# A change to a kernel

A Trainium2 kernel in raw Bass. Each change is traced through the code before it is run; then its result is given, and at the end why.

## The inputs

From the reference program:

~~~python
D_MODEL = 1024
BATCH = 1
SEQ = 512
DEPTH = 1
CHUNK = 64
QBLK = 128
A_QBLK = CHUNK
HEAD_DIM = 64
A_HEADS = 8
A_DIM = A_HEADS * HEAD_DIM
IDX_HEADS = 8
IDX_DIM = 64
TOPK_MAX = 256
B_HEADS = 8
B_DIM = B_HEADS * HEAD_DIM
C_HEADS = 4
C_HEAD_DIM = 128
C_DIM = C_HEADS * C_HEAD_DIM
N_MEM = 256
N_BRANCH = 3
D_FF = ((8 * D_MODEL // 3 + 255) // 256) * 256
REL_BUCKETS = 32
REL_MAX_DIST = 128
EPS = 1e-6
SPLIT_SIZES = (A_DIM, A_DIM, A_DIM, IDX_HEADS * IDX_DIM, IDX_DIM, IDX_HEADS,
               B_DIM, B_DIM, B_DIM, C_DIM, N_BRANCH * D_MODEL)
N_IN = sum(SPLIT_SIZES)
DEPTH_2 = 2
N_A = DEPTH_2 // 2
N_B = DEPTH_2 - N_A
PLE_DIM = 256
ROPE_THETA = 10000.0
A_HEADS_2 = 4
A_DQK = 128
A_DV = 256
A_QK = A_HEADS_2 * A_DQK
A_VW = A_HEADS_2 * A_DV
A_CONV = 4
A_CHUNK = 64
A_COLS = 2 * A_QK + 3 * A_VW + 2 * A_HEADS_2
B_KV_HEADS = 4
B_HD = 128
DILATED_GROUPS = ((128, 1), (512, 4), (2048, 16))
B_GROUPS = len(DILATED_GROUPS)
B_QW = B_GROUPS * B_KV_HEADS * B_HD
def setup_inputs(seed=0):
    out = dict(first_inputs(seed))
    for name, value in second_inputs(seed + 1).items():
        if name != "x":
            out[name + "_2"] = value
    return out
def setup_inputs(seed=0):
    import zlib
    import numpy as np
    out = dict(_drawn_inputs(seed))
    spreads = {}
    factors = {'b_gate': 8.0,
     'g_mem': 8.0,
     'g_mix_post': 3.319,
     'g_ffn_pre': 3.147,
     'g_ffn_post': 4.719,
     'hnorm_a_2': 3.598,
     'norm_kv_2': 8.0,
     'knorm_2': 8.0,
     'norm_b_2': 8.0,
     'qnorm_b_2': 8.0,
     'ple_norm_2': 7.307}
    for name, (base, spread) in spreads.items():
        noise = np.random.default_rng([zlib.crc32(name.encode()), seed]).standard_normal(out[name].shape)
        drawn = base * np.exp(spread * noise) if base else spread * noise
        out[name] = __import__('jax').numpy.asarray(drawn.astype(out[name].dtype))
    for name, factor in factors.items():
        out[name] = (out[name] * factor).astype(out[name].dtype)
    return out
~~~

## The kernel

This version passes the check below. Parts that the changes do not touch are left out, as marked.

~~~python
from contextlib import ExitStack
import math
import numpy as np
import concourse.bass as bass
from concourse import mybir
F32 = mybir.dt.float32
F32R = mybir.dt.float32r
ALU = mybir.AluOpType
ACT = mybir.ActivationFunctionType
AX_X = mybir.AxisListType.X
ds = bass.ds
P = 128
S = 512
NT = S // P
D = 1024
KD = D // P
SLAB = 2048
HALF = 512
# ... lines 19 to 28 left out
C_AQ, C_AK, C_AV, C_IQ, C_IK = 0, 512, 1024, 1536, 2048
C_BQ, C_BV, C_CQ, C_GATE = 2120, 3144, 3656, 4168
STAGES = [("mk", 2), ("mv", 2), ("cq", 2), ("ik", 1), ("iq", 2), ("aqk", 4), ("av", 2), ("bqk", 4),
# ... lines 32 to 37 left out
BASE, EV_A, EV_V, COUNT = {}, {}, {}, dict(STAGES)
# ... lines 39 to 41 left out
        BASE[name], EV_A[name], EV_V[name] = g, a, v
# ... lines 43 to 48 left out
TR = {}
# ... lines 50 to 60 left out
def transposed_bank(name, k):
    if name in SEAMS:
        first = 2 * (BASE[SEAMS[name]] % 2)
# ... lines 64 to 70 stand in the diff
for _name, _k in STAGES:
    if _name in GROUPS:
        GROUP_NO[_name] = _n
# ... lines 74 to 113 left out
IK_W = 72
# ... lines 115 to 129 left out
def over_slabs(eng, stage, body, first=0, count=None, unroll=2):
# ... lines 131 to 142 left out
def _program(nc, A, ctx):
# ... lines 144 to 154 left out
    w_hi = place("w_hi", 32, 2 * SLAB, F32R)
    w_lo = place("w_lo", 48, 2 * SLAB, F32R)
    h_hi = place("h_hi", 64, KD * S, F32R)
    h_lo = place("h_lo", 80, KD * S, F32R)
# ... lines 159 to 189 left out
    ROW = NT * D
# ... lines 191 to 206 left out
    bv = arena("bv", 64, NT * HALF)
# ... lines 208 to 210 left out
    aqkT = arena("aqkT", 32, 8 * S)
    ya_hi, ya_lo = arena("ya_hi", 32, 4 * S, F32R), arena("ya_lo", 40, 4 * S, F32R)
    av = arena("av", 58, NT * HALF)
# ... lines 214 to 221 left out
    gate = [arena(f"gate{a}", 80 + 2 * a, S) for a in range(2)]
# ... lines 223 to 230 left out
    o2, z2 = arena("o2", 33, ROW), arena("z2", 49, ROW)
# ... lines 232 to 246 left out
    q3 = [arena(f"q3{g}", 48 + 8 * g, NT * HALF) for g in range(3)]
# ... lines 248 to 257 left out
    banks = ctx.enter_context(nc.psum_tensor("banks", [P, 8, 512], F32))
# ... lines 259 to 269 left out
    hi_made, lo_made, slab_used = sem("hi_made"), sem("lo_made"), sem("slab_used")
    ev_a, ev_v = sem("emptied_by_scalar"), sem("emptied_by_vector")
# ... lines 272 to 276 left out
    chain_v, chain_a = sem("vector_chain"), sem("scalar_chain")
# ... lines 278 to 300 left out
    seam_lo, rows_made = sem("seam_slab_lo_piece"), sem("projected_rows_gained")
    first_lo = sem("first_slabs_lo")
    out_done = sem("out_done")
    def slot_of(tensor, slot, words=SLAB):
        return tensor[:, slot * SLAB:slot * SLAB + words]
    def wait_tile(eng, stage, t, c=0):
        if t < NT - 1:
            eng.wait_ge(tile_done, (NT - 1) * (GROUP_NO[stage] + c) + t + 1)
# ... lines 309 to 315 stand in the diff
                buf[:, TILE_AT[3]:TILE_AT[3] + 2 * P].rearrange("p (t c) -> p t c", t=2)]
    def squares_no(norm, t, pre):
        return SQUARES[norm] + ((3, 4, 7, 8) if pre else (1, 2, 5, 6))[t]
    weights = {n: A[n] for n in A}
    w_in = weights["w_in"]
    block = ctx.enter_context(nc.Block())
    @block.sync
    def _(sp):
        first = slot_of(raw, 0).rearrange("p (k c) -> p k c", k=KD)
# ... lines 325 to 332 left out
        def load(stage, pieces, first=0, count=None, unroll=2):
            def body(i, s, j):
                g, slot, _ = at(BASE[stage], i, s, unroll)
                if BASE[stage] + s >= 2:
                    sp.wait_ge(lo_made, g - 1)
                for dst, src in pieces(slot, s, j):
                    sp.dma_start(dst, src).then_inc(slab_in[slot], 16)
            over_slabs(sp, stage, body, first, count, unroll)
        def columns(w, c0, rows=D, width=256):
            kt = rows // P
            def pieces(slot, s, j):
                dst = slot_of(raw, slot, kt * width).rearrange("p (k c) -> p k c", k=kt)
                src = w[:, ds(c0 + width * j, width)].rearrange("(k p) c -> p k c", p=P)
                return [(dst[:, q:q + kt // 2], src[:, q:q + kt // 2]) for q in (0, kt // 2)]
            return pieces
        def load_wide(stage, w):
            per = COUNT[stage] // WIDE[stage]
            for s in range(COUNT[stage]):
                g = BASE[stage] + s
                c, row = s // per, s % per * HALF
                dst = slot_of(raw, g % 2).rearrange("p (k c) -> p k c", k=4)
                sp.wait_ge(lo_made, g - 1)
                for q in (0, 2):
                    sp.dma_start(dst[:, q:q + 2], w[row + q * P:row + (q + 2) * P, HALF * c:HALF * (c + 1)].rearrange("(k p) c -> p k c", p=P)
                                 ).then_inc(slab_in[g % 2], 16)
        def full_rows(w):
            def pieces(slot, s, j):
                return [(slot_of(raw, slot)[:, q * D:(q + 1) * D], w[ds(256 * j + q * P, P), :]) for q in range(2)]
            return pieces
        def index_pieces(slot, s, j):
            dst = slot_of(raw, slot, KD * IK_W).rearrange("p (k c) -> p k c", k=KD)
            src = w_in[:, C_IK:C_IK + IK_W].rearrange("(k p) c -> p k c", p=P)
            return [(dst[:, q:q + 4], src[:, q:q + 4]) for q in (0, 4)]
        load("mk", columns(A["w_mem_kv"], 0), 1, 1)
        for row, v in ((40, A["norm_b_2"]), (48, A["ple_norm_2"][0]), (56, A["ple_norm_2"][1]), (V_BGATE, A["b_gate"])):
            sp.dma_start(vec_rows[row:row + v.shape[0] // P, :], v.rearrange("(k p) -> k p", p=P)).then_inc(ld_vec, 16)
        for t in (0, 2):
            sp.dma_start(R3[:, t:t + 2], A["x"][t * P:(t + 2) * P, :].rearrange("(t p) d -> p t d", p=P)).then_inc(ld_x[t // 2], 16)
            if t == 0:
                load("mv", columns(A["w_mem_kv"], HALF), 0, 1)
        sp.dma_start(sq[:, P:], A["c_sq"][:, P:]).then_inc(ld_const, 16)
        load("mv", columns(A["w_mem_kv"], HALF), 1, 1)
        load("cq", columns(w_in, C_CQ))
# ... lines 376 to 384 stand in the diff
                branch, col0 = s % 3, (2 * i + s // 3) * P
                up = A[("w_up_a", "w_up_b", "w_up_c")[branch]]
                sp.wait_ge(lo_made, g - 1)
                sp.dma_start(slot_of(raw, slot, KD * P).rearrange("p (k c) -> p k c", k=KD),
                             w_in[:, ds(C_GATE + branch * D + col0, P)].rearrange("(k p) c -> p k c", p=P)).then_inc(slab_in[slot], 16)
                sp.dma_start(slot_of(raw, slot, 12 * P)[:, KD * P:].rearrange("p (k c) -> p k c", k=4),
                             up[:, ds(col0, P)].rearrange("(k p) c -> p k c", p=P)).then_inc(slab_in[slot], 16)
        load("wout", full_rows(A["w_out"]))
        def ffn_pieces(slot, s, j):
            dst = slot_of(raw, slot).rearrange("p (b k c) -> p b k c", b=2, k=KD)
            return [(dst[:, b], A["w_ffn_in"][:, ds(b * D_FF + j * P, P)].rearrange("(k p) c -> p k c", p=P)) for b in range(2)]
        load("ffn_in", ffn_pieces)
        load("ffn_out", full_rows(A["w_ffn_out"]))
        def gate_pieces(slot, s, j):
            dst = slot_of(raw, slot, KD * P).rearrange("p (k c) -> p k c", k=KD)
            return [(dst[:, :, 32 * b:32 * b + 4], A["w_in_a_2"][:, 4096 + 4 * b:4100 + 4 * b].rearrange("(k p) c -> p k c", p=P))
                    for b in range(2)]
        load("gt2", gate_pieces)
        load("qk2", columns(A["w_in_a_2"], 0))
        load_wide("v2", A["w_in_a_2"][:, 1024:2048])
        load_wide("o2", A["w_in_a_2"][:, 2048:3072])
# ... lines 406 to 415 left out
        for c in range(2):
            for t in range(NT):
                sp.wait_ge(r_cols, 8 + 4 * c + t + 1)
                sp.dma_start(A["out"][t * P:(t + 1) * P, HALF * c:HALF * (c + 1)], R3[:, t, HALF * c:HALF * (c + 1)]).then_inc(out_done, 16)
        sp.wait_ge(out_done, 128)
    @block.gpsimd
    def _(pool):
        pool.memset(half_neg[:], -0.5).then_inc(raw_init, 1)
        def split_lo(g0, g1):
            def one(g, slot):
                pool.wait_ge(hi_made, g + 1)
                pool.tensor_tensor(slot_of(w_lo, slot), slot_of(raw, slot), slot_of(w_hi, slot).bitcast(F32),
                                   ALU.subtract).then_inc(lo_made, 1)
# ... lines 429 to 438 left out
        def lo_quarter(g, quarter, piece_made=None):
# ... lines 440 to 445 left out
            if quarter == 3:
                ins.then_inc(lo_made, 1)
# ... lines 448 to 562 left out
        for step in range(16):
# ... lines 564 to 577 left out
    def _(pe):
        def mm(out, lhsT, rhs, start, stop, **kw):
            return pe.matmul(out, lhsT, rhs, start=start, stop=stop, **kw)
        def mm3(out, l_hi, l_lo, r_hi, r_lo, start, stop):
            mm(out, l_hi, r_hi, start, False)
            mm(out, l_hi, r_lo, False, False)
            return mm(out, l_lo, r_hi, False, stop)
# ... lines 585 to 606 left out
        def wait_slab(stage, i, s, j, unroll=2, whole=True):
            g, slot, _ = at(BASE[stage], i, s, unroll)
            for ev, table, share in ((ev_a, EV_A, 0), (ev_v, EV_V, 1)):
                if stage in WHOLE or SHARES.get(stage, (1, 1))[share] == 0:
                    pe.wait_ge(ev, table[stage])
                elif BASE[stage] + s >= 2:
                    pe.wait_ge(ev, table[stage] + j - 1)
            if whole:
                pe.wait_ge(lo_made, g + 1)
            return slot
        def transposed_ahead(name, rows, tok_tiles=NT, begun=False):
            def ready(k):
# ... lines 619 to 626 left out
        def slabs_after(ready, stage, body, first, count):
# ... lines 628 to 630 left out
            else:
                over_slabs(pe, stage, body, first, count)
        def in_quarters(stage, s, ready=None):
            g = BASE[stage] + s
            def both(k):
                if ready is not None:
                    ready(k)
                if k in (0, 2, 4):
                    pe.wait_ge(first_lo, 3 * g + k // 2 + 1)
                elif k == 6:
                    pe.wait_ge(lo_made, g + 1)
            return both
        def gemm_T(stage, x_hi, x_lo, kt=KD, tok=S, first=0, count=None, after=None, whole=True):
            def body(i, s, j, ready=None):
                slot = wait_slab(stage, i, s, j, whole=whole or ready is None)
                hi = slot_of(w_hi, slot).rearrange("p (k c) -> p k c", k=kt)
                lo = slot_of(w_lo, slot).rearrange("p (k c) -> p k c", k=kt)
                order = [(b, k) for b in range(2) for k in range(kt)] if tok == S else [(b, k) for k in range(kt) for b in range(2)]
                for b, k in order:
                    if b == 0 and ready is not None:
                        ready(k)
                    ins = mm3(banks[:, 2 * slot + b, 0:tok], hi[:, k, b * P:(b + 1) * P], lo[:, k, b * P:(b + 1) * P],
# ... lines 653 to 659 stand in the diff
                pe.wait_ge(lo_made, g + 1)
                hi, lo = (slot_of(w, g % 2).rearrange("p (k c) -> p k c", k=4) for w in (w_hi, w_lo))
                if s and between is not None:
                    between()
# ... lines 664 to 670 stand in the diff
                        ins = mm3(banks[:, 4 * half + t, :], x_hi[:, at_], x_lo[:, at_], hi[:, k % 4, :], lo[:, k % 4, :], k == 0, k == kt - 1)
                    if s == per - 1 and t < NT - 1:
                        ins.then_inc(tile_done, 1)
                    if after_tile is not None and (s, t) in after_tile:
                        after_tile[s, t]()
                ins.then_inc(slab_used, 1)
        def wait_emptied(a, v):
            pe.wait_ge(ev_a, a)
            pe.wait_ge(ev_v, v)
        def gemm_rows(stage, x_hi, x_lo, kt=KD, tok=S, width=256, first=0, count=None, after=None, between=None, whole=True, begun=0):
            def body(i, s, j, ready=None):
                slot = wait_slab(stage, i, s, j, whole=whole or ready is None)
                hi = slot_of(w_hi, slot, kt * width).rearrange("p (k c) -> p k c", k=kt)
                lo = slot_of(w_lo, slot, kt * width).rearrange("p (k c) -> p k c", k=kt)
                tiles = tok // P
                order = [(t, k) for t in range(tiles) for k in range(kt)] if tok == S else [(t, k) for k in range(kt) for t in range(tiles)]
                for t, k in order[begun:]:
                    b, c = divmod(t, tiles // 2)
                    if between is not None and (t, k) == (1, 0):
                        between()
                    at_ = slice(k * tok + t * P, k * tok + (t + 1) * P)
                    if t == 0 and ready is not None:
                        ready(k)
                    ins = mm3(banks[:, 2 * slot + b, c * width:(c + 1) * width], x_hi[:, at_], x_lo[:, at_],
                              hi[:, k, :], lo[:, k, :], k == 0, k == kt - 1)
                ins.then_inc(slab_used, 1)
            slabs_after(after, stage, body, first, count)
# ... lines 698 to 727 left out
        gemm_T("cq", h_hi, h_lo, whole=False, after=in_quarters("cq", 0, lambda k: pe.wait_ge(t_lo, TR["x"] + k + 1)))
# ... lines 729 to 739 left out
        def products_beside(beside, step):
            for stage, s, b, k in in_step(beside, step):
# ... lines 742 to 747 left out
                if in_pieces and b == 0 and k == 6:
                    pe.wait_ge(lo_made, BASE["iq"] + 1)
                hi, lo = (slot_of(w, slot).rearrange("p (k c) -> p k c", k=KD) for w in (w_hi, w_lo))
                ins = mm3(banks[:, 2 * slot + b, :], hi[:, k, b * P:(b + 1) * P], lo[:, k, b * P:(b + 1) * P],
                          h_hi[:, k * S:(k + 1) * S], h_lo[:, k * S:(k + 1) * S], k == 0, k == KD - 1)
                if (b, k) == (1, KD - 1):
                    ins.then_inc(slab_used, 1)
        slot = wait_slab("ik", 0, 0, 0)
        hi, lo = (slot_of(w, slot, KD * IK_W).rearrange("p (k c) -> p k c", k=KD) for w in (w_hi, w_lo))
# ... lines 757 to 759 left out
        ins.then_inc(slab_used, 1)
        pe.wait_ge(t_lo, TR["ffnA"])
        pe.wait_ge(ev_a, EV_A["ik"])
        pe.wait_ge(ev_v, EV_V["ik"])
        U_C, U_A, U_D = 0, 16, 48
        for step in range(16 + LAG_OUT):
# ... lines 766 to 772 left out
            if step >= LAG_OUT:
# ... lines 774 to 780 left out
                for m in range(2):
                    ins = mm(banks[:, 7, t * P:(t + 1) * P], mv[:, m * HALF + h * P:m * HALF + (h + 1) * P],
                             probT[(U_C + u) % 2][:, m * P:(m + 1) * P], m == 0, m == 1)
                ins.then_inc(at_out, 1)
            if step == 1:
                pe.wait_ge(ev_v, EV_V["ik"] + 1)
# ... lines 787 to 789 left out
            for j, pair, t in score_pairs(step):
                pe.wait_ge(ev_a, EV_A["iq"] + 1 + pair // 2)
                pe.wait_ge(ev_v, EV_V["iq"] + 1 + pair // 2)
# ... lines 793 to 797 left out
                       ikT[rows, 0:(t + 1) * P], True, True).then_inc(x_mm, 1)
            if step == 13:
                pe.wait_ge(x_relu, 12)
# ... lines 801 to 809 stand in the diff
                w = (t + 1) * P
                mm(banks[:, 4 + m % 2, 0:w], aqkT[rows, (h // 2) * S + t * P:(h // 2) * S + (t + 1) * P],
                   aqkT[rows, (4 + h // 2) * S:(4 + h // 2) * S + w], True, True).then_inc(at_log, 1)
        def pair_outputs(n):
            pe.wait_ge(at_trc, U_A + n + 2)
            if n == 0:
                pe.wait_ge(ev_a, EV_A["bqk"])
                pe.wait_ge(ev_v, EV_V["bqk"])
# ... lines 818 to 820 left out
            for kt in range(t + 1):
                for b in range(2):
                    h = 2 * pair + b
                    ins = mm(banks[64 * b:64 * b + 64, 7, t * P:(t + 1) * P], av[:, kt * HALF + h * 64:kt * HALF + (h + 1) * 64],
                             probT[b][:, kt * P:(kt + 1) * P], kt == 0, kt == t, skip_group_check=True)
# ... lines 826 to 840 stand in the diff
            if step > LAG_OUT and step % 2 == 1:
                pair_outputs(step - LAG_OUT - 1)
            products_beside(BESIDE_A, step)
        def gate_weights(slot):
            return (slot_of(w, slot, 12 * P).rearrange("p (k c) -> p k c", k=12) for w in (w_hi, w_lo))
        def gate_logits(slot, first, stop):
            hi, lo = gate_weights(slot)
            for k in range(first, stop):
                mm3(banks[:, 2 * slot, :], hi[:, k], lo[:, k], h_hi[:, k * S:(k + 1) * S], h_lo[:, k * S:(k + 1) * S], k == 0, k == KD - 1)
        def gate_slab(i, s, up_free=None, begun=0):
            slot = wait_slab("gate", i, s, s + 6 * i, 6)
            hi, lo = gate_weights(slot)
            gate_logits(slot, begun, KD)
            if up_free is not None:
                up_free()
            for k in range(4):
                ins = mm3(banks[:, 2 * slot + 1, :], hi[:, KD + k], lo[:, KD + k], y_hi[s % 3][:, k * S:(k + 1) * S],
                          y_lo[s % 3][:, k * S:(k + 1) * S], k == 0, k == 3)
            ins.then_inc(slab_used, 1)
# ... lines 860 to 873 left out
        def stick_pair(p):
# ... lines 875 to 877 left out
            for kt in range(NT):
                for b in range(2):
                    h = 2 * p + b
                    ins = mm(banks[64 * b:64 * b + 64, p % 2, kt * P:], bv[:, kt * HALF + h * 64:kt * HALF + (h + 1) * 64],
                             stick_a[h % 4][:, TILE_AT[kt]:TILE_AT[kt] + TILE_N[kt]], kt == 0, kt == NT - 1, skip_group_check=True)
# ... lines 883 to 903 stand in the diff
                pe.wait_ge(sums_made, 1)
            if step == 8:
                pe.wait_ge(st_a, 14)
                gate_logits(wait_slab("gate", 0, 0, 0, 6), 0, 2)
            if step <= 8:
# ... lines 909 to 914 left out
                if step == 8:
                    gate_logits(BASE["gate"] % 2, 2, 3)
# ... lines 917 to 921 left out
            if step == 8:
                gate_slab(0, 0, begun=3)
# ... lines 924 to 930 left out
        def gemm_whole(stage, x_hi, x_lo, ready=None, ahead_of_last=None):
# ... lines 932 to 937 left out
            for s, products in turns:
                slot = (BASE[stage] + s) % 2
                pe.wait_ge(lo_made, BASE[stage] + s + 1)
                hi, lo = (slot_of(w, slot).rearrange("p (q d) -> p q d", q=2) for w in (w_hi, w_lo))
                for q, t in products:
# ... lines 943 to 947 left out
                    if n == 1 and q == 0:
                        pe.wait_ge(ev_v, EV_V[stage] - 6 + 2 * t)
                    elif s == 0 and (q, t) == (0, 0):
                        wait_emptied(EV_A[stage], EV_V[stage])
                    at_ = slice(k * S + t * P, k * S + (t + 1) * P)
# ... lines 953 to 958 left out
                if s == 0 or t == NT - 1:
                    ins.then_inc(slab_used, 1)
        def pieces_in(stage, s, first_piece, at_products):
            def ready(b, k):
                if (b, k) in at_products:
# ... lines 964 to 966 left out
                    else:
                        pe.wait_ge(lo_made, BASE[stage] + s + 1)
            return ready
        def by_halves(name, slabs):
            for half, t0 in (("A", 0), ("B", 2)):
                if half == "B":
                    pe.wait_ge(t_lo, TR[name + half])
                transposes(name + half, rows_of(xs), 4, tok_tiles=t0 + 2, first_tile=t0)
                c = slice(t0 * P, (t0 + 2) * P)
                for n, (bank, blocks, weights_of, made) in enumerate(slabs):
                    for b, k in [(b, k) for k0 in (0, 4) for b in range(blocks) for k in range(k0, k0 + 4)]:
                        if n == 0 and b == 0:
                            pe.wait_ge(t_lo, TR[name + half] + k + 1)
# ... lines 980 to 983 left out
                        at_ = slice(k * S + c.start, k * S + c.stop)
                        ins = mm3(banks[:, bank + b, c], weights_of(w_hi, b, k), weights_of(w_lo, b, k), h_hi[:, at_], h_lo[:, at_],
                                  k == 0, k == KD - 1)
                    if half == "B":
                        ins.then_inc(slab_used, 1)
# ... lines 989 to 991 left out
        def body_ffn(i, s, j, ready=None):
            slot = wait_slab("ffn_in", i, s, j, whole=ready is None)
            for b in range(2):
                hi, lo = (slot_of(w, slot).rearrange("p (b k c) -> p b k c", b=2, k=KD) for w in (w_hi, w_lo))
# ... lines 996 to 1034 left out
        gemm_wide("z2", 1, h_hi, h_lo, 1, after_tile={(0, 0): gate_columns, (1, 2): lambda: head_logits(0)})
        for step in range(1, 4 + 1):
# ... lines 1037 to 1064 left out
        def gated_addition(g_name, gate_stage, plain_stage, p_hi, p_lo, between=None):
# ... lines 1066 to 1090 left out
        gemm_wide("kv3", 0, hk_hi, hk_lo, 0, ready=lambda k: pe.wait_ge(t_lo, TR["kv3"] + k + 1),
                  bank_free=lambda t: pe.wait_ge(t_lo, TR["kv3"] + t + 1), after_tile={(0, 2): columns_1})
        gemm_wide("kv3", 1, hk_hi, hk_lo, 1, between=normalised_0, after_tile={(1, 1): normalised_1})
        def rope_transposes(group):
            half = (group + 1) % 2
# ... lines 1096 to 1152 left out
        for step in range(16 + LAG_OUT):
# ... lines 1154 to 1186 left out
    def _(act):
# ... lines 1188 to 1199 left out
        def split_hi(i, stage, s, unroll=2):
            if BASE[stage] + s + 1 >= SLABS:
                return
            g, slot, turn = at(BASE[stage], i, s + 1, unroll)
            words = {BASE["ik"]: KD * IK_W, BASE["gt2"]: KD * P}.get(BASE[stage] + s + 1, SLAB)
            act.wait_ge(slab_in[slot], 32 * (turn + 1))
            if BASE[stage] + s + 1 >= 2:
                act.wait_ge(slab_used, g - 1)
            act.activation(slot_of(w_hi, slot, words), slot_of(raw, slot, words), ACT.Copy).then_inc(hi_made, 1)
        def each_slab(stage, empty, first=0, count=None, unroll=2, split_first=True):
            def body(i, s, j, split=True):
                if split:
                    split_hi(i, stage, s, unroll)
                g, slot, _ = at(BASE[stage], i, s, unroll)
                if empty is not None:
                    act.wait_ge(slab_used, g + 1)
                    empty(i, s, j, slot)
            if split_first:
                over_slabs(act, stage, body, first, count, unroll)
            else:
                body(0, 0, 0, False)
                over_slabs(act, stage, body, 1, (COUNT[stage] if count is None else count) - 1, unroll)
        def to_T(dst, tok=S, scale=1.0, shift=0):
            def empty(i, s, j, slot):
                act.activation(dst[:, ds((2 * j + shift) * tok, tok)], banks[:, 2 * slot, 0:tok], ACT.Copy, scale=scale).then_inc(ev_a, 1)
            return empty
        def to_rows(dst, width, tiles=NT):
            rows = dst[:].rearrange("p (t d) -> p t d", d=width)
            def empty(i, s, j, slot, scale=1.0):
                act.activation(rows[:, 0:tiles // 2, ds(256 * j, 256)],
                               banks[:, 2 * slot, 0:128 * tiles].rearrange("p (t c) -> p t c", c=256), ACT.Copy, scale=scale).then_inc(ev_a, 1)
            return empty
        def sigmoid_T(dst):
            def empty(i, s, j, slot):
                act.activation(dst[:, ds(2 * j * S, 2 * S)], flat[:, 1024 * slot:1024 * slot + 1024], ACT.Sigmoid).then_inc(ev_a, 1)
            return empty
        def sigmoid_rows(dst):
            rows = dst[:].rearrange("p (t d) -> p t d", d=D)
            def empty(i, s, j, slot):
                act.activation(rows[:, :, ds(256 * j, 256)], flat[:, 1024 * slot:1024 * slot + 1024].rearrange("p (t c) -> p t c", c=256),
                               ACT.Sigmoid).then_inc(ev_a, 1)
# ... lines 1241 to 1251 left out
        def split_group(stage, c, split_first=True):
            per = COUNT[stage] // WIDE[stage]
            for s in range(per * c, per * (c + 1)):
                if s or split_first:
                    split_hi(0, stage, s)
# ... lines 1257 to 1262 left out
        def half_hi(name, gain, first, tiles):
            c = slice(0, 256) if name[-1] == "A" else slice(256, 512)
            for k in range(first, tiles):
                act.wait_ge(t_done, TR[name] + k + 1)
                act.activation(h_hi[:, k * S + c.start:k * S + c.stop], banks[:, transposed_bank(name, k), c], ACT.Copy,
                               scale=col[:, gain + k:gain + k + 1]).then_inc(t_hi, 1)
        def transposed_hi(name, tiles, gain, dst, tok=S, first=0):
            for k in range(first, tiles):
                n = TR[name] + k
                act.wait_ge(t_done, n + 1)
                scale = 1.0 if gain is None else col[:, gain + k:gain + k + 1]
# ... lines 1274 to 1278 left out
        def copy_probs(u, dst, n, tr=None):
# ... lines 1280 to 1282 left out
            act.activation(dst[:, 0:n], banks[:, 6, 0:n], ACT.Copy).then_inc(at_trc, 1)
        U_C, U_A, U_D = 0, 16, 48
        def first_halves(stage, s):
            g = BASE[stage] + s
            at_ = (g % 2) * SLAB
            if g >= 2:
                act.wait_ge(slab_used, g - 1)
# ... lines 1290 to 1293 left out
            act.activation(w_hi[:, at_:at_ + SLAB // 2], raw[:, at_:at_ + SLAB // 2], ACT.Copy).then_inc(first_half_hi, 1)
            if g:
                act.activation(w_hi[:, at_ + SLAB // 2:at_ + SLAB], raw[:, at_ + SLAB // 2:at_ + SLAB], ACT.Copy).then_inc(hi_made, 1)
# ... lines 1297 to 1300 left out
        act.activation(w_hi[:, SLAB // 2:SLAB], raw[:, SLAB // 2:SLAB], ACT.Copy).then_inc(hi_made, 1)
# ... lines 1302 to 1312 left out
        act.wait_ge(slab_used, BASE["mk"] + 2)
# ... lines 1314 to 1318 left out
        act.wait_ge(slab_used, BASE["mv"] + 1)
# ... lines 1320 to 1326 left out
        act.wait_ge(slab_used, BASE["mv"] + 2)
# ... lines 1328 to 1334 left out
        def beside(slabs, step, empty):
            for stage, s in slabs_finished(slabs, step):
                act.wait_ge(slab_used, BASE[stage] + s + 1)
# ... lines 1338 to 1340 left out
        def index_keys(i, s, j, slot):
            act.activation(ikT[0:64, :], banks[0:64, 2 * slot, :], ACT.Copy)
            act.activation(ikT[64:128, :], banks[0:64, 2 * slot, :], ACT.Copy).then_inc(ev_a, 1)
        def index_relus(step):
            for j, pair, t in score_pairs(step):
# ... lines 1346 to 1348 left out
                for b in range(2):
                    at_ = 2 * (j % 2) + b
                    act.activation(relu[:, at_ * S:at_ * S + (t + 1) * P], banks[:, score_bank(j) + b, 0:(t + 1) * P], ACT.Relu,
                                   scale=0.125).then_inc(x_relu, 1)
        each_slab("ik", index_keys)
        empty_c = {("iq", 0): to_T(iqT), ("iq", 1): to_T(iqT), ("aqk", 0): to_T(aqkT, scale=0.125)}
        for step in range(16 + LAG_OUT):
# ... lines 1356 to 1361 left out
            if (step - LAG_OUT) % 4 == 3 and step >= LAG_OUT:
                h = (step - LAG_OUT) // 4
                act.wait_ge(at_out, U_C + 4 * h + 4)
                act.activation(yc_hi[:, h * S:(h + 1) * S], banks[:, 7, :], ACT.Copy).then_inc(at_hi, 1)
# ... lines 1366 to 1368 left out
        act.wait_ge(x_acc, 24)
        act.wait_ge(bias_out, 16)
# ... lines 1371 to 1377 stand in the diff
                u = U_A + step - LAG_T
                copy_probs(u, probT[u % 2], (head_and_tile(step - LAG_T)[1] + 1) * P)
            if step < 32:
                exponents(U_A + step, prob[(U_A + step) % 4], (head_and_tile(step)[1] + 1) * P)
            if (step - LAG_OUT) % 8 == 7 and step >= LAG_OUT:
                pair = (step - LAG_OUT) // 8
# ... lines 1384 to 1391 stand in the diff
            ins.then_inc(chain_a, 1)
            return links[0]
        for step in range(8 + 2):
            if step < 8:
# ... lines 1396 to 1403 left out
                for n, c in enumerate((LATER, FIRST)):
                    act.wait_ge(chain_a, made[n])
                    made[n] = chained(act.activation(e[:, c], e[:, c], ACT.Exp, scale=-1.0))
            for n, c in enumerate((LATER, FIRST)):
# ... lines 1408 to 1410 left out
                if 1 <= step <= 8:
                    h = step - 1
# ... lines 1413 to 1420 stand in the diff
                pair = (step - 3) // 2
                if pair == 3:
                    split_hi(0, "gate", 1, 6)
                act.wait_ge(st_pv, pair + 1)
                act.activation(yb_hi[:, pair * S:(pair + 1) * S], banks[:, pair % 2, :], ACT.Copy).then_inc(st_hi, 1)
        act.wait_ge(st_r, 16)
        act.preload_act_table_set("sigmoid_and_others")
        def gate_of(i, s, j, slot):
            act.wait_ge(ev_v, EV_V["gate"] + j - 1)
            ft = 2 * i + s // 3
            act.activation(gate[slot][:], banks[:, 2 * slot, :], ACT.Sigmoid,
                           bias=col[:, ds(V_BGATE + KD * (s % 3) + ft, 1)]).then_inc(ev_a, 1)
        def gate_slab(i, s, split=True):
            if split:
                split_hi(i, "gate", s, 6)
            g, slot, _ = at(BASE["gate"], i, s, 6)
            act.wait_ge(slab_used, g + 1)
# ... lines 1438 to 1443 left out
        def scaled_rows(norm, first):
            act.wait_ge(n_rs, PRE_ROOTS[norm])
            for t in range(first, NT):
                m = NT * NORMS[norm] + t
                act.activation(xs[:, t * D:(t + 1) * D], R3[:, t], ACT.Copy, scale=rstd[:, m:m + 1]).then_inc(n_xs_act, 1)
# ... lines 1449 to 1477 left out
        act.wait_ge(ev_v, EV_V["ffn_in"])
        act.dma_start(gain_row[:], A["g_ffn_post"].partition_broadcast(P)).then_inc(ld_gain, 16)
        def ffn_gate(i, s, j, slot):
            act.wait_ge(ev_v, EV_V["ffn_in"] + j)
            act.activation(ff_sig[:], banks[:, 2 * slot, :], ACT.Sigmoid).then_inc(ev_a, 1)
        act.preload_act_table_set("sigmoid_and_others")
        for s in range(2):
            act.wait_ge(slab_used, BASE["ffn_in"] + s + 1)
# ... lines 1486 to 1491 left out
        act.wait_ge(ev_v, EV_V["gt2"])
        act.dma_start(gain_row[:, 0:P], A["knorm_2"].partition_broadcast(P)).then_inc(ld_gain, 16)
        act.dma_start(gain_row[:, P:2 * P], A["qnorm_b_2"].partition_broadcast(P)).then_inc(ld_gain, 16)
        def conv_sigmoid(i, s, j, slot):
# ... lines 1496 to 1498 left out
            act.activation(convsig[1][:], conv[1][:], ACT.Sigmoid).then_inc(ev_a, 1)
        act.wait_ge(slab_used, BASE["qk2"])
# ... lines 1501 to 1515 left out
                wait_tile(act, "v2", t, c)
# ... lines 1517 to 1543 left out
        for step in range(4 + 2):
# ... lines 1545 to 1599 left out
        def rope_squares(group):
            stage, c = ("kv3", 0) if group == 0 else ("q3", group - 1)
            half = 0 if group == 0 else (group + 1) % 2
            for t in range(NT):
                wait_tile(act, stage, t, c)
                m = NT * NORMS["kv3"] + t
                act.activation(rope_sq[:, t * HALF:(t + 1) * HALF], banks[:, 4 * half + t, :], ACT.Square,
                               scale=rstd[:, m:m + 1] if group == 0 else 1.0).then_inc(rp_sq, 1)
# ... lines 1608 to 1616 left out
        def rope_copies(group):
            half = (group + 1) % 2
            for h in range(4):
                n = 4 * group + h
                dst = k3T[:, h * S:(h + 1) * S] if group == 0 else q3T[:, (n - 4) * S:(n - 3) * S]
# ... lines 1622 to 1635 left out
            wait_tile(act, "kv3", t, 1)
# ... lines 1637 to 1659 left out
        for step in range(16 + LAG_OUT):
# ... lines 1661 to 1677 left out
    def _(dve):
# ... lines 1679 to 1683 left out
        def each_slab(stage, empty, first=0, count=None):
            def body(i, s, j):
                g, slot, _ = at(BASE[stage], i, s)
                dve.wait_ge(slab_used, g + 1)
                empty(i, s, j, slot)
            over_slabs(dve, stage, body, first, count)
        def to_T(dst, tok=S, scale=1.0):
            def empty(i, s, j, slot):
                dve.tensor_scalar(dst[:, ds((2 * j + 1) * tok, tok)], banks[:, 2 * slot + 1, 0:tok], scale, None, ALU.mult).then_inc(ev_v, 1)
            return empty
        def to_rows(dst, width, tiles=NT):
            rows = dst[:].rearrange("p (t d) -> p t d", d=width)
            def empty(i, s, j, slot):
                dve.tensor_copy(rows[:, tiles // 2:tiles, ds(256 * j, 256)],
                                banks[:, 2 * slot + 1, 0:128 * tiles].rearrange("p (t c) -> p t c", c=256)).then_inc(ev_v, 1)
            return empty
# ... lines 1700 to 1702 left out
        def add_rows(stage):
            def empty(i, s, j, slot):
                for b in range(2):
                    part = R3[:, 2 * b:2 * b + 2, ds(256 * j, 256)]
                    ins = dve.tensor_tensor(part, banks[:, 2 * slot + b, :].rearrange("p (t c) -> p t c", c=256), part, ALU.add)
                ins.then_inc(ev_v, 1)
# ... lines 1709 to 1722 left out
        def scaled_rows(norm, root_no, src, dst, tiles=NT):
# ... lines 1724 to 1726 left out
        def half_lo(name, gain, first, tiles):
            c = slice(0, 256) if name[-1] == "A" else slice(256, 512)
            for k in range(first, tiles):
                at_ = slice(k * S + c.start, k * S + c.stop)
# ... lines 1731 to 1733 left out
        def transposed_lo(name, tiles, gain, hi, lo, tok=S, first=0):
            for k in range(first, tiles):
                n = TR[name] + k
                dve.wait_ge(t_hi, n + 1)
                scale = 1.0 if gain is None else col[:, gain + k:gain + k + 1]
                dve.scalar_tensor_tensor(out=lo[:, k * tok:(k + 1) * tok], in0=banks[:, transposed_bank(name, k), 0:tok], scalar=scale,
                                         in1=hi[:, k * tok:(k + 1) * tok].bitcast(F32), op0=ALU.mult, op1=ALU.subtract).then_inc(t_lo, 1)
# ... lines 1741 to 1745 left out
        def output_lo(count, bank, hi, lo, k):
            dve.wait_ge(at_hi, count)
            dve.tensor_tensor(lo[:, k * S:(k + 1) * S], bank, hi[:, k * S:(k + 1) * S].bitcast(F32), ALU.subtract).then_inc(at_lo, 1)
# ... lines 1749 to 1764 left out
        dve.wait_ge(ev_a, EV_A["mk"] + 2)
        dve.wait_ge(ev_v, EV_V["mk"] + 2)
# ... lines 1767 to 1777 left out
        def beside(slabs, step, empty):
            for stage, s in slabs_finished(slabs, step):
                dve.wait_ge(slab_used, BASE[stage] + s + 1)
# ... lines 1781 to 1785 left out
        def index_sums(step):
            for j, pair, t in score_pairs(step):
                for b in range(2):
                    h, at_ = 2 * pair + b, 2 * (j % 2) + b
# ... lines 1790 to 1799 left out
        for step in range(16 + LAG_OUT):
# ... lines 1801 to 1817 left out
        for step in (14, 15):
# ... lines 1819 to 1823 left out
            diag = masks[:, ROW_AT[t] + t * P:ROW_AT[t] + (t + 1) * P]
            ins = dve.tensor_tensor(diag, diag, const("adm"), ALU.add)
        link(ins)
# ... lines 1827 to 1832 stand in the diff
            src, eight = (work if rnd else masks)[:, c], top8[:, 8 * (t - 1):8 * t]
            if n >= 3:
                dve.wait_ge(selected, n - 2)
            if phase == 0:
                dve.max(out=eight, in_=src).then_inc(selected, 1)
# ... lines 1838 to 1844 stand in the diff
                select(n_now)
                n_now += 1
            if n_now == n_select:
                dve.wait_ge(selected, n_select)
# ... lines 1849 to 1856 stand in the diff
                u, t = U_A + step, head_and_tile(step)[1]
                n = (t + 1) * P
                dve.wait_ge(at_log, u + 1)
                dve.wait_ge(at_tr, u - 3)
                dve.wait_ge(offset_made, step + 1)
                dve.tensor_tensor_reduce(out=prob[u % 4][:, 0:n], in0=banks[:, 4 + u % 2, 0:n], in1=offset[step % 2][:, 0:n], scale=-1.0,
# ... lines 1863 to 1865 left out
                normalise(U_A + step - 1, prob[(U_A + step - 1) % 4], (head_and_tile(step - 1)[1] + 1) * P)
            if (step - LAG_OUT) % 8 == 7 and step >= LAG_OUT:
# ... lines 1868 to 1874 stand in the diff
                at_z = stick_at(step)
                dve.wait_ge(st_ln, 2 * step + n + 1)
# ... lines 1877 to 1889 left out
                    dve.wait_ge(st_r, 2 * step)
                dve.tensor_copy(sp_hi[:, c], sp_raw[:, c]).then_inc(st_sp, 1)
# ... lines 1892 to 1899 stand in the diff
                dve.tensor_tensor(yb_lo[:, pair * S:(pair + 1) * S], banks[:, pair % 2, :], yb_hi[:, pair * S:(pair + 1) * S].bitcast(F32),
                                  ALU.subtract).then_inc(st_lo, 1)
        with dve.Fori(0, KD // 2) as i:
            for s in range(6):
                g, slot, _ = at(BASE["gate"], i, s, 6)
                j, ft, branch = s + 6 * i, 2 * i + s // 3, s % 3
                dve.wait_ge(ev_a, EV_A["gate"] + j + 1)
                dst = summed if branch == 0 else term
                dve.tensor_tensor(dst[:], gate[slot][:], banks[:, 2 * slot + 1, :], ALU.mult).then_inc(ev_v, 1)
                dve.wait_ge(ev_v, EV_V["gate"] + j + 1)
# ... lines 1910 to 1912 left out
                if branch == 2:
                    hi, lo = merged_hi[:, ds(ft * S, S)], merged_lo[:, ds(ft * S, S)]
                    dve.tensor_copy(hi, summed[:]).then_inc(merge_step, 1)
                    dve.wait_ge(merge_step, 3 * ft + 3)
                    dve.tensor_tensor(lo, summed[:], hi.bitcast(F32), ALU.subtract).then_inc(lo_merged, 1)
                    dve.wait_ge(lo_merged, ft + 1)
        def projection(stage, post, pre, gains_loaded, tiles_before, name):
# ... lines 1920 to 1933 left out
            def added(t):
                if t < NT - 1:
                    dve.wait_ge(rows_made, rows_before + t + 1)
                else:
                    dve.wait_ge(ev_v, EV_V[stage] + 1)
# ... lines 1939 to 1966 left out
        def ffn_product(i, s, j, slot):
            dve.wait_ge(ev_a, EV_A["ffn_in"] + j + 1)
# ... lines 1969 to 1971 left out
            dve.wait_ge(ev_v, EV_V["ffn_in"] + j + 1)
            hi, lo = f_hi[:, ds(j * S, S)], f_lo[:, ds(j * S, S)]
            dve.tensor_copy(hi, ff_prod[:]).then_inc(ffn_step, 1)
            dve.wait_ge(ffn_step, 2 * j + 2)
            dve.tensor_tensor(lo, ff_prod[:], hi.bitcast(F32), ALU.subtract).then_inc(lo_ffn, 1)
# ... lines 1977 to 1980 left out
        dve.wait_ge(slab_used, BASE["gt2"] + 1)
# ... lines 1982 to 1985 left out
        dve.wait_ge(ev_v, EV_V["qk2"])
# ... lines 1987 to 2020 left out
                wait_tile(dve, "v2", t, c)
# ... lines 2022 to 2039 left out
        for step in range(4 + 2):
# ... lines 2041 to 2137 left out
            wait_tile(dve, "kv3", t, 1)
            dve.tensor_scalar(v3[:, t * HALF:(t + 1) * HALF], banks[:, 4 + t, :], root_of("kv3", t), None, ALU.mult).then_inc(ev_v, 1)
# ... lines 2140 to 2180 left out
        for step in range(16 + LAG_OUT):
# ... lines 2182 to 2228 left out
~~~

## The check

Each version is built for the chip and then run in the instruction-level simulator with its race detector on. The run must end, and the outputs must be finite and agree with the reference within bounds. A version can fail by a data race, a semaphore race, a deadlock, NaN or inf, wrong values, a read of memory that it has not written, or a refusal by the build. The simulator fills memory that was never written with NaN and refuses most reads of bytes that still belong to an earlier tile.

## Change 1, to the kernel above

~~~diff
--- before.py
+++ after.py
@@ -64,7 +64,7 @@
         return (2 - first, 3 - first, first + 1, 4, 2 - first, 3 - first, 5, 4)[k]
     return {"mem": (4, 5, 6, 7, 2, 3, 4, 5)[k % 8], "kv3": k, "b3": k % 4, "y2": k, "p0": 4 + k, "y2b": 4 + (k - 2) % 4, "g0": (0, 1, 4, 5, 6, 7, 4, 5)[k % 8], "g1": (0, 1, 4, 5, 6, 7, 4, 5)[k % 8]}.get(name, 4 + (TR[name] + k) % 4)
 PIECES = {"post": 2, "fpost": 2, "g0": 2, "kv3": 2, "g1": 2}
-WIDE = {"v2": 2, "o2": 2, "z2": 2, "wout2": 2, "pg0": 2, "kv3": 2, "q3": 3, "wout3": 2, "pg1": 2}
+WIDE = {"av": 1, "bv": 1, "v2": 2, "o2": 2, "z2": 2, "wout2": 2, "pg0": 2, "kv3": 2, "q3": 3, "wout3": 2, "pg1": 2}
 GROUPS = {**{n: 1 for n in WHOLE}, **WIDE}
 GROUP_NO = {}
 _n = 0
@@ -309,7 +309,7 @@
         else:
             eng.wait_ge(slab_used, BASE[stage] + COUNT[stage] // GROUPS[stage] * (c + 1))
     def stick_at(h):
-        return 1024 + 1536 * (h % 2)
+        return 2560 - 1536 * (h % 2)
     LATER, FIRST = slice(512, PACK), slice(0, 512)
     def diagonals(buf):
         return [buf[:, 0:1024].rearrange("p (t c) -> p t c", t=2)[:, :, 0:P],
@@ -376,9 +376,9 @@
         load("ik", index_pieces)
         load("iq", columns(w_in, C_IQ))
         load("aqk", columns(w_in, C_AQ))
-        load("av", columns(w_in, C_AV))
+        load_wide("av", w_in[:, C_AV:C_AV + HALF])
         load("bqk", columns(w_in, C_BQ))
-        load("bv", columns(w_in, C_BV))
+        load_wide("bv", w_in[:, C_BV:C_BV + HALF])
         with sp.Fori(0, KD // 2) as i:
             for s in range(6):
                 g, slot, _ = at(BASE["gate"], i, s, 6)
@@ -653,7 +653,7 @@
                               x_hi[:, k * tok:(k + 1) * tok], x_lo[:, k * tok:(k + 1) * tok], k == 0, k == kt - 1)
                 ins.then_inc(slab_used, 1)
             slabs_after(after, stage, body, first, count)
-        def gemm_wide(stage, c, x_hi, x_lo, half, kt=KD, ready=None, bank_free=None, between=None, after_tile=None):
+        def gemm_wide(stage, c, x_hi, x_lo, half, kt=KD, ready=None, bank_free=None, between=None, after_tile=None, begun=0):
             per = kt // 4
             for s in range(per):
                 g = BASE[stage] + per * c + s
@@ -664,7 +664,7 @@
                 for t in range(NT):
                     if s == 0 and bank_free is not None:
                         bank_free(t)
-                    for k in range(4 * s, 4 * s + 4):
+                    for k in range(max(4 * s, begun if t == 0 else 0), 4 * s + 4):
                         if t == 0 and ready is not None:
                             ready(k)
                         at_ = slice(k * S + t * P, k * S + (t + 1) * P)
@@ -801,9 +801,12 @@
             products_beside(BESIDE_C, step)
         pe.wait_ge(x_relu, 24)
         gemm_T("aqk", h_hi, h_lo, first=1, count=3)
-        gemm_rows("av", h_hi, h_lo)
+        gemm_wide("av", 0, h_hi, h_lo, 1)
         def pair_logits(n):
             pe.wait_ge(at_neg, U_A + n)
+            if n == 0:
+                pe.wait_ge(ev_a, EV_A["av"] + 1)
+                pe.wait_ge(ev_v, EV_V["av"] + 1)
             for m in (n, n + 1):
                 h, t = head_and_tile(m)
                 rows = slice(64 * (m % 2), 64 * (m % 2) + 64)
@@ -826,15 +829,16 @@
                     if kt == t:
                         ins.then_inc(at_out, 1)
         def first_rows_of_bv(k0, k1):
-            slot = wait_slab("bv", 0, 0, 0)
-            hi, lo = (slot_of(w, slot).rearrange("p (k c) -> p k c", k=KD) for w in (w_hi, w_lo))
+            wait_emptied(EV_A["bv"], EV_V["bv"])
+            pe.wait_ge(lo_made, BASE["bv"] + 1)
+            hi, lo = (slot_of(w, BASE["bv"] % 2).rearrange("p (k c) -> p k c", k=4) for w in (w_hi, w_lo))
             for k in range(k0, k1):
-                mm3(banks[:, 2 * slot, 0:256], h_hi[:, k * S:k * S + P], h_lo[:, k * S:k * S + P], hi[:, k, :], lo[:, k, :], k == 0, k == KD - 1)
+                mm3(banks[:, 0, :], h_hi[:, k * S:k * S + P], h_lo[:, k * S:k * S + P], hi[:, k, :], lo[:, k, :], k == 0, False)
         for step in range(32 + LAG_OUT):
             if step < 32 and step % 2 == 0:
                 pair_logits(step)
             if step >= 33:
-                first_rows_of_bv(*((0, 3), (3, 6), (6, 8))[step - 33])
+                first_rows_of_bv(*((0, 1), (1, 3), (3, 4))[step - 33])
             if 0 <= step - LAG_T < 32:
                 u = U_A + step - LAG_T
                 attn_transposes(u, prob[u % 4], head_and_tile(u - U_A)[1] + 1)
@@ -883,21 +887,17 @@
             ins.then_inc(st_pv, 1)
         def first_stick_z():
             pe.wait_ge(at_lo, 8)
-            pe.wait_ge(ev_a, EV_A["bv"] + 1)
-            pe.wait_ge(ev_v, EV_V["bv"] + 1)
             stick_z_mm(0, (1, 3, 2))
             stick_z_mm(0, (0,))
-        gemm_rows("bv", h_hi, h_lo, count=1, begun=KD)
-        gemm_rows("bv", h_hi, h_lo, first=1, count=1, between=first_stick_z)
+        gemm_wide("bv", 0, h_hi, h_lo, 0, between=first_stick_z, begun=4)
         for step in range(1, 8 + 2):
             if step < 8:
                 for n, tiles in enumerate(((1, 3, 2), (0,))):
                     if step >= 2:
                         pe.wait_ge(st_a, 2 * (step - 2) + n + 1)
+                    elif n == 0:
+                        wait_emptied(EV_A["gate"], EV_V["gate"])
                     stick_z_mm(step, tiles)
-            if step == 3:
-                pe.wait_ge(ev_a, EV_A["gate"])
-                pe.wait_ge(ev_v, EV_V["gate"])
             if step >= 3 and step % 2 == 1:
                 stick_pair((step - 3) // 2)
             if step == 1:
@@ -1371,7 +1371,12 @@
         act.dma_start(bias[:].rearrange("p (h j) -> p h j", h=8), bass.AP(scratch, 1, [[1, P], [SPAN, 8], [1, S]])).then_inc(ld_bias, 16)
         each_slab("aqk", to_T(aqkT, scale=0.125), 1, 1)
         each_slab("aqk", to_T(aqkT), 2, 2)
-        each_slab("av", to_rows(av, HALF))
+        def wide_rows(stage, half, dst):
+            for t in (0, 2):
+                wait_tile(act, stage, t)
+                act.activation(dst[:, t * HALF:(t + 1) * HALF], banks[:, 4 * half + t, :], ACT.Copy).then_inc(ev_a, 1)
+        split_group("av", 0)
+        wide_rows("av", 1, av)
         empty_a = {("bqk", s): to_T(bqkT, scale=0.125 if s < 2 else 1.0) for s in range(4)}
         for step in range(32 + LAG_OUT):
             if 0 <= step - LAG_T < 32:
@@ -1384,8 +1389,7 @@
                 act.wait_ge(at_out, U_A + 8 * pair + 8)
                 act.activation(ya_hi[:, pair * S:(pair + 1) * S], banks[:, 7, :], ACT.Copy).then_inc(at_hi, 1)
             beside(BESIDE_A, step, empty_a)
-        each_slab("bv", to_rows(bv, HALF), 0, 1)
-        split_hi(0, "bv", 1)
+        split_hi(0, "bv", 0)
         act.preload_act_table_set("natural_log_exp_and_others")
         def chained(ins):
             links[0] += 1
@@ -1413,8 +1417,8 @@
                     act.wait_ge(st_r, 2 * h + n + 1)
                     act.activation(stick_a[h % 4][:, c], flat[:, stick_at(h) + c.start:stick_at(h) + c.stop], ACT.Exp).then_inc(st_a, 1)
             if step == 0:
-                act.wait_ge(slab_used, BASE["bv"] + 2)
-                to_rows(bv, HALF)(0, 1, 1, (BASE["bv"] + 1) % 2)
+                wide_rows("bv", 0, bv)
+                split_hi(0, "bv", 1)
             if step == 2:
                 split_hi(0, "gate", 0, 6)
             if step >= 3 and step % 2 == 1:
@@ -1827,6 +1831,9 @@
         dve.tensor_copy(masks[:, 0:P], const("adm"))
         dve.wait_ge(bias_out, 16)
         n_select = 2 * (NT - 1) * TOPK // 8
+        def wide_rows(stage, half, t, dst):
+            wait_tile(dve, stage, t)
+            dve.tensor_copy(dst[:, t * HALF:(t + 1) * HALF], banks[:, 4 * half + t, :]).then_inc(ev_v, 1)
         def select(n):
             rnd, phase, t = n // 6, n // 3 % 2, 1 + n % 3
             c = slice(ROW_AT[t], ROW_AT[t] + (t + 1) * P)
@@ -1838,7 +1845,7 @@
             else:
                 dve.match_replace(out=work[:, c], in_to_replace=eight, in_values=src, imm_value=TAKEN).then_inc(selected, 1)
         n_now = 0
-        to_empty = [("aqk", s, to_T(aqkT, scale=0.125 if s < 2 else 1.0)) for s in range(1, 4)] + [("av", s, to_rows(av, HALF)) for s in range(2)]
+        to_empty = [("aqk", s, to_T(aqkT, scale=0.125 if s < 2 else 1.0)) for s in range(1, 4)] + [("av", t, None) for t in (1, 3)]
         share = -(-n_select // len(to_empty))
         for n, (stage, s, empty) in enumerate(to_empty):
             while n_now < min(n_select, share * (n + 1)):
@@ -1849,8 +1856,11 @@
                 for t in range(1, NT):
                     ins = dve.tensor_scalar(score_row(t), work[:, ROW_AT[t]:ROW_AT[t] + (t + 1) * P], TAKEN, NEG, ALU.not_equal, ALU.mult)
                 ins.then_inc(mask_made, 1)
-            dve.wait_ge(slab_used, BASE[stage] + s + 1)
-            empty(0, s, s, (BASE[stage] + s) % 2)
+            if stage == "av":
+                wide_rows("av", 1, s, av)
+            else:
+                dve.wait_ge(slab_used, BASE[stage] + s + 1)
+                empty(0, s, s, (BASE[stage] + s) % 2)
         empty_a = {("bqk", s): to_T(bqkT, scale=0.125 if s < 2 else 1.0) for s in range(4)}
         for step in range(32 + LAG_OUT):
             if step < 32:
@@ -1868,7 +1878,6 @@
                 pair = (step - LAG_OUT) // 8
                 output_lo(5 + pair, banks[:, 7, :], ya_hi, ya_lo, pair)
             beside(BESIDE_A, step, empty_a)
-        each_slab("bv", to_rows(bv, HALF), 0, 1)
         dve.tensor_copy(sums_r[:], sq[:, SQ["ntri"] * P:(SQ["ntri"] + 2) * P]).then_inc(sums_made, 1)
         for step in range(8 + 2):
             for n, c in enumerate((LATER, FIRST)) if step < 8 else ():
@@ -1892,8 +1901,8 @@
                 dve.wait_ge(st_sp, 2 * step + n + 1)
                 dve.tensor_tensor(sp_lo[:, c], sp_raw[:, c], sp_hi[:, c].bitcast(F32), ALU.subtract).then_inc(st_sl, 1)
             if step == 0:
-                dve.wait_ge(slab_used, BASE["bv"] + 2)
-                to_rows(bv, HALF)(0, 1, 1, (BASE["bv"] + 1) % 2)
+                for t in (1, 3):
+                    wide_rows("bv", 0, t, bv)
             if step >= 3 and step % 2 == 1:
                 pair = (step - 3) // 2
                 dve.wait_ge(st_hi, pair + 1)
~~~

### Trace

1. Hunks in order.
- `WIDE` gains `av` and `bv`, so `GROUPS`, `GROUP_NO` and every `tile_done` target of `wait_tile` move.
- `stick_at(h)` changes from 1024, 2560 for even, odd `h` to 2560, 1024.
- SP loads `av` and `bv` by `load_wide`: four k-tiles of 512 columns per slab.
- `gemm_wide` gains `begun`.
- PE: `av` goes to banks 4-7, `pair_logits(0)` gains two waits, and `first_rows_of_bv` writes bank 0.
- PE: `bv` goes to banks 0-3 with `first_stick_z` between its slabs. The step 3 wait moves to step 1.
- Scalar and Vector: `wide_rows` replaces the slab evictions, and `split_hi(0, "bv", 1)` moves into step 0.

2. Slab numbers. `STAGES` gives mk 0-1, mv 2-3, cq 4-5, ik 6, iq 7-8, aqk 9-12, av 13-14, bqk 15-18. The loads then run bv, gate, so bv is 19-20 and gate starts at 21. The old code agrees: head 0's z lay in bank 2 onward while bv slab 1 was computed, so that slab had slot 0. Gate slab 0 therefore has slot 1.

3. Do the counters hold? `av`: `per` = 2. At s=1 tiles 0, 1, 2 each increment `tile_done`, which makes NT-1 = 3 per group, the multiplier in `wait_tile`. Tile 3 waits `slab_used` >= 13+2, given by the two slab increments. Scalar increments `ev_a` for t=0, 2 and Vector `ev_v` for t=1, 3: two each, the number that two slabs gave before. The lines that step `_n` are left out. These counts balance.

4. Loads: g=13 has row 0 and g=14 row 512. Each is two DMAs of 16, which meets `32 * (turn + 1)`. The slot holds 4*512 = 2048 words. Wide hi/lo views use the same layout, k%4.

5. Are banks 4-7 free for `av`? `x_relu` 24 was waited for. The aqk product at j=3 waits for `ev_a` and `ev_v` at table+2, so slab 1 was emptied by both engines, after their C loops. The Trainium skill gives both queues as strict FIFO, so their earlier bank 4-7 reads precede. This is ordered.

6. Who protects `av` results from A attention? Logits for m=0, 1 go to banks 4 and 5. The new waits at `EV_A["av"] + 1` and `EV_V["av"] + 1` cover t=0 (bank 4) and t=1 (bank 5). Bank 6 needs `prob`, whose `exponents` follow Scalar's t=2 copy. The body of `attn_transposes` is left out, but its data comes through that chain. Bank 7 waits for `EV_V["bqk"]`, which is all of av. This closes too.

7. `first_rows_of_bv`: steps 33, 34, 35 give k 0, 1-2, 3. Bank 0 was last used by bqk slab 18 (slot 0). `wait_emptied(EV_A["bv"], EV_V["bv"])` means that all four bqk slabs are emptied. Could it hang? Slab 19's hi split comes, as the shape of `beside` suggests, after `slab_used` for bqk slab 2, and the old step 33 already needed `lo_made` 20. Nothing Scalar or Vector does before that eviction depends on PE step 33. No cycle is visible.

8. `bv`, s=0: t=0 has `range(4, 4)`, empty, and its `ins` increments nothing. t=1..3 fill banks 1-3 with k=0..3. At s=1, t=0 resumes at k=4 with `start` False, so bank 0 keeps its sum. Correct for all eight k.

9. `first_stick_z` writes from `stick_at(0)` = 2560, bank 5 on. `at_lo` 8 covers bank 7, and Vector's earlier logit reads by queue order. `at_trc` was waited for by `pair_outputs`, covering bank 6. Head 1 goes to 1024, banks 2-4, and now waits for `wait_emptied(EV_A["gate"], EV_V["gate"])`, which is all of bv. `stick_pair` in banks 0 and 1 from step 3 lies behind the same wait. The start of the heads is sound.

10. Splits: `split_hi(0, "bv", 0)` makes g=20 and waits for `slab_used` 19. The moved one makes g=21 at step 0 and waits for 20. Gate 0 and 1 then make 22 and 23. The order is intact. Pool's matching lines are left out.

11. What happens at the end of the heads, where the swap matters? The old code had head 6 at 1024 (banks 2-4) and head 7 at 2560 (banks 5-7). The new `stick_at(7)` = 2560 - 1536 = 1024, so head 7 lives in banks 2-4 and its `FIRST` slice is exactly bank 2.

12. PE step 8 runs `pe.wait_ge(st_a, 14)` and `gate_logits(wait_slab("gate", 0, 0, 0, 6), 0, 2)`. Slot 1 makes the output `banks[:, 2 * slot, :]` = bank 2, words 1024-1535. `st_a` counts two per head, so 14 means heads 0-6 are finished. Head 7 would need 16. Does another wait cover it? `wait_slab` adds `ev_a`/`ev_v` at the gate table minus 1 and `lo_made` 22. Those concern bv and the weights, not head 7. None closes it.

13. Who still uses bank 2? Vector at step 7 takes `at_z = stick_at(step)` = 1024 and waits for `st_ln`. Its read line is left out, but the address serves it. Scalar at its step 8 has h=7: `act.wait_ge(st_r, 2 * h + n + 1)`, then `flat[:, stick_at(h) + c.start:...]` with Exp. For `FIRST` that is words 1024-1535, followed by `st_a` 16.

14. PE writes k=0, 1 into bank 2 before head 7's final step. It writes k=2 inside step 8 and then `gate_slab(0, 0, begun=3)` writes k=3..7. No printed wait puts Scalar's last `Exp` before these. Scalar reads bank 2 while PE may write it, a same-bank, same-quadrant pair that the Trainium skill's PSUM page calls a collision.

15. Values suffer as well: k=0 has `start` True, so it replaces head 7's z in bank 2, and later sums mix both uses. That damage is finite. The unordered accesses appear during the run.

16. Weighing: the new bv and av paths balance, and no hang was found. The parity swap leaves the gate prefetch guarded for head 6 while head 7 occupies its bank. The forecast is a data race on PSUM bank 2 between PE's gate logits and the Scalar/Vector reads of head 7, ahead of wrong values.

Verdict before the run: it fails with a data race (chance of passing: 4 in 100).

### Result

The version failed with a data race.

~~~text
PsumBankConflict: PSUM bank conflict (core 0): PE WRITE(banks) and the earlier DVE READ(banks) both use PSUM bank 2, partitions 0-31, and nothing orders them: the earlier instruction is DVE instruction #436 and engine PE is only synchronized with DVE instructions through #430.
Prior Instruction I-10648 : DVE TensorScalarPtr wait:S[stick_sp_lo]>=14 out=[dt.float32@sp_raw_103_set:[[1280, 128], [1, 512]]] in=[dt.float32@banks_set+1024:[[4096, 128], [1, 512]], 0, dt.float32@stick_a3_102_set:[[1280, 128], [1, 512]]] op0=AluOpType.max reverse0=False op1=AluOpType.add reverse1=False apply_transpose=False is_tensor_scalar_addr=False is_scalar_tensor_tensor=True is_tensor_tensor_scan=False negate_second_output=False  update:S[vector_chain]++1
Current Instruction I-3177 :  PE Matmult wait:S[lo_made]>=22 out=[dt.float32@banks_set+1024:[[4096, 128], [1, 512]]] in=[dt.float32r@h_hi_53_set:[[4096, 128], [1, 512]], dt.float32r@w_hi_51_set+2048:[[4096, 128], [1, 128]]] start_tensor_calc=True stop_tensor_calc=False tile_size=(128, 128) tile_position=(0, 0) 
~~~

## Trying a fix

Steps 11 to 14 found it: DVE #436 reads head 7's `FIRST` slice in bank 2, while PE, ordered only through #430, starts gate slab 0. The repair must put every gate product after `st_a` 16, hence after head 7's sums; waiting earlier would deadlock.

~~~diff
--- before.py
+++ after.py
@@ -903,7 +903,4 @@
             if step == 1:
                 pe.wait_ge(sums_made, 1)
-            if step == 8:
-                pe.wait_ge(st_a, 14)
-                gate_logits(wait_slab("gate", 0, 0, 0, 6), 0, 2)
             if step <= 8:
                 h = step - 1
@@ -913,6 +910,4 @@
                 pe.wait_ge(st_sl, 2 * h + 1)
                 stick_sums(h, sp_lo, later).then_inc(st_r, 1)
-                if step == 8:
-                    gate_logits(BASE["gate"] % 2, 2, 3)
                 first = [(0, kt) for kt in range(NT)]
                 pe.wait_ge(st_sp, 2 * h + 2)
@@ -921,5 +916,6 @@
                 stick_sums(h, sp_lo, first).then_inc(st_r, 1)
             if step == 8:
-                gate_slab(0, 0, begun=3)
+                pe.wait_ge(st_a, 16)
+                gate_slab(0, 0)
         pe.wait_ge(st_lo, 3)
         gate_slab(0, 1, lambda: pe.wait_ge(st_lo, 4))
~~~

All eight gate products and the bank 3 product now follow head 7's last `Exp`, and `gate_slab` still calls `wait_slab` and increments `slab_used` once. The new wait should not hang if the left-out lines before it likely issue head 7's sums, which raise `st_r` to 16. The remaining risks are those left-out lines and a later fault of the wide stages that the conflict hid; both look smaller than the chance of a pass. Chance of passing: 86 in 100.

The patched version passed the check.

The pass confirms that `st_a` 16 is enough order for gate slab 0's bank 2 and does not hang there; the patched version was not run on a chip. The patch cures the fault and gives up the overlap with head 7's end. "must put every gate product after `st_a` 16" is too strong: products kept off head 7's banks need no such wait.

## Why change 1 failed

The deciding rule, from the message and the Trainium skill's PSUM page, is that two engines on one bank and quadrant must be ordered. Before the change head 7 lay in banks 5 to 7, and the old count guarded head 6.

A chip would be harmed (not run). Overlap is a `PSUM_COLLISION`. Even without overlap, gate k=0 overwrites head 7's logits before Scalar's last `Exp`: that `Exp` waits for `st_r` 16, which PE raises with head 7's last `stick_sums`, issued after gate k=0.

The trace in hindsight. The forecast was right. Step 11 decided it by computing head 7's place, and step 12 by counting which heads the wait covers. Step 14 singled out Scalar's last `Exp`; the reported pair is PE against the Vector read that step 13 had placed at `at_z`, with its line left out. The message's weight offset fits the slot 1 of steps 2 and 12. Steps 3, 6, 7 and 10 leaned partly on left-out lines: the `_n` step, `attn_transposes`, `beside` and Pool. The patched version keeps those counts and waits, so the simulator raises no objection to them. Step 15's overwriting is the same fault, closed by the later wait; wrong values were not reported by a run.

To carry over. When a change swaps which PSUM banks alternating heads use, recompute the last head's banks as well as the first's. Then check that each other use of those banks is ordered, by a wait count or by another chain, against the head now living there.
